# A change to a kernel

A Trainium2 kernel in raw Bass. Each change is traced through the code before it is run; then its result is given, and at the end why.

## The inputs

From the reference program:

~~~python
D_MODEL = 2048
BATCH = 1
SEQ = 256
DEPTH = 1
CONV_WIDTH = D_MODEL // 2
CONV_K = 3
HEAD_DIM = 128
ATTN_WIDTH = D_MODEL // 2
N_HEADS = ATTN_WIDTH // HEAD_DIM
D_FF = 4 * D_MODEL
BLOCK_Q = 128
EPS = 1e-6
SPLIT_SIZES = (CONV_WIDTH, CONV_WIDTH, CONV_WIDTH,
               ATTN_WIDTH, ATTN_WIDTH, ATTN_WIDTH,
               N_HEADS, D_MODEL, D_MODEL)
IN_COLS = sum(SPLIT_SIZES)
SPLIT_POINTS = tuple(int(v) for v in np.cumsum(SPLIT_SIZES)[:-1])
ATTN_WIDTH_2 = D_MODEL // 2
ATTN_HEAD_DIM = 128
N_ATTN_HEADS = ATTN_WIDTH_2 // ATTN_HEAD_DIM
SSM_WIDTH = D_MODEL - ATTN_WIDTH_2
SSM_HEAD_DIM = 64
N_SSM_HEADS = SSM_WIDTH // SSM_HEAD_DIM
N_SSM_GROUPS = 2
SSM_HEADS_PER_GROUP = N_SSM_HEADS // N_SSM_GROUPS
D_STATE = 128
SSM_CONV = 4
SSM_CHUNK = 256
SSM_CONV_CH = SSM_WIDTH + 2 * N_SSM_GROUPS * D_STATE
MOBA_BLOCK = 256
MOBA_TOPK = 3
MOBA_Q_CHUNK = 32
REL_BUCKETS = 32
REL_MAX_DIST = 128
FFN_DIM = 5632
FFN_CONV = 3
_drawn_inputs = setup_inputs
def setup_inputs(seed=0):
    out = dict(first_inputs(seed))
    for name, value in second_inputs(seed + 1).items():
        if name != "x":
            out[name + "_2"] = value
    return out
def setup_inputs(seed=0):
    import zlib
    import numpy as np
    out = dict(_drawn_inputs(seed))
    spreads = {}
    factors = {'g_mix': 2.786,
     'b_gate': 8.0,
     'g_mlp': 3.231,
     'g_final': 2.797,
     'b_ada_2': 3.964,
     'norm_mix_g_2': 3.108,
     'rel_bias_2': 3.818,
     'attn_norm_g_2': 5.19,
     'conv_ssm_b_2': 32.357,
     'd_skip_2': 196.433,
     'ssm_norm_g_2': 5.956,
     'norm_ffn_g_2': 3.938,
     'conv_ffn_b_2': 21.662}
    for name, (base, spread) in spreads.items():
        noise = np.random.default_rng([zlib.crc32(name.encode()), seed]).standard_normal(out[name].shape)
        drawn = base * np.exp(spread * noise) if base else spread * noise
        out[name] = __import__('jax').numpy.asarray(drawn.astype(out[name].dtype))
    for name, factor in factors.items():
        out[name] = (out[name] * factor).astype(out[name].dtype)
    return out
~~~

## The kernel

This version passes the check below. Parts that the changes do not touch are left out, as marked.

~~~python
from collections import namedtuple
from contextlib import ExitStack
import numpy as np
import concourse.bass as bass
from concourse import mybir
from concourse.alu_op_type import AluOpType as ALU
F32 = mybir.dt.float32
F32R = mybir.dt.float32r
ACT = mybir.ActivationFunctionType
AX_X = mybir.AxisListType.X
P = 128
T = 256
D = 2048
NC = D // P
EPS = 1e-6
FAR = -1e30
N_HEADS = 8
# ... lines 18 to 32 left out
REL_W = 384
VEC_SIZES = [("g_mix", 16), ("g_mlp", 16), ("b_gate", 32), ("conv_w", 24), ("b_f", 8), ("g_final", 16),
             ("b_ada", 96), ("g_mix2", 16), ("g_attn", 8), ("ssm_w", 48), ("ssm_b", 12),
             ("dt_bias", 16), ("a_log", 16), ("d_skip", 8), ("g_ssm", 8), ("g_ffn", 16),
             ("ffn_w", 264), ("ffn_b", 88), ("g_out", 16)]
VEC_AT, _n = {}, 0
for _name, _size in VEC_SIZES:
# ... lines 40 to 46 stand in the diff
          ("ff", FF_GROUPS * GROUP1), ("in2", 24), ("in2_conv", CONV_CH), ("in2_z", 8), ("out2", 16),
          ("ffn", FFN_GROUPS * GROUP2)]
PAIR0, _n = {}, 0
for _name, _size in STREAM:
    PAIR0[_name] = _n
    _n += _size // 2
ADA0 = {"gate": 0, "conv_in": 10, "v": 26, "qk": 32, "mix": 48, "ff": 64}
# ... lines 54 to 57 left out
OUT_PARTS = [(0, 4), (4, 4), (8, 4), (12, 2), (14, 2)]
Z_BLOCKS = 44
CREDIT = 4
Tiles = namedtuple("Tiles", "qs vtok prob probT dec0 dec1")
def build(nc, t):
# ... lines 63 to 70 stand in the diff
                sems[name] = ctx.enter_context(nc.semaphore(name.replace(".", "_")))
            return sems[name]
        U = nc.alloc_sbuf_tensor_at("U", [P, NC, 2 * T], F32R, offset=base)
        G = nc.alloc_sbuf_tensor_at("G", [P, NC, 2, T], F32, offset=base)
        Z = nc.alloc_sbuf_tensor_at("Z", [P, Z_BLOCKS, T], F32, offset=base + NC * 2 * T * 4)
        B = nc.alloc_sbuf_tensor_at("B", [P, NC, 2 * T], F32R, offset=base + NC * 2 * T * 4)
        X = sb("X", [P, NC, T])
        H = sb("H", [P, NC, 2 * T], F32R)
# ... lines 79 to 84 left out
        con = sb("con", [P, CONST_N])
# ... lines 86 to 89 left out
        scratch = sb("scratch", [P, 3072])
        small = sb("small", [P, 496])
# ... lines 92 to 99 left out
        wf_raw = scratch[:, 2816:2944].rearrange("p (k n) -> p k n", k=NC)
        wdt_raw = scratch[:, 2560:2816].rearrange("p (k n) -> p k n", k=NC)
        rel = sb("rel", [REL_BUCKETS + 1, 8])
        relhot = Z[0:REL_BUCKETS + 1, 36:38, :].rearrange("p a t -> p (a t)")[:, 0:REL_W]
        relrow = Z[0:8, 38:40, :].rearrange("p a t -> p (a t)")[:, 0:REL_W]
        bank = [ctx.enter_context(nc.psum_tensor(f"bank{i}", [P, 512], F32)) for i in range(8)]
        std = bank[4][:, T:2 * T]
# ... lines 107 to 115 stand in the diff
        def work(i):
            return scratch[:, i * T:(i + 1) * T]
        half = [work(0), work(1)]
        total = [work(2), work(3)]
        gate_total = [work(2), work(6)]
        wide = [work(4), work(5)]
        narrow_rows = scratch[0:32, 1024:1536]
        conv = [work(6), work(7)]
        half2 = [work(8), work(9)]
        sig = [work(10), work(11)]
        c_sigs = [scratch[:, 1024:2048], scratch[:, 2048:3072]]
# ... lines 127 to 134 stand in the diff
        relb = pair_at(idle, 3328, T)
        ssm_w = pair_at(idle, 3840, 384)
        cbm = pair_at(idle, 4608, 384)
        xd = idle[:, 5376:7424]
# ... lines 139 to 150 left out
        def piece(sp, pair, s, tiles, tile_pair, first=False):
            if not first:
                sp.wait_ge(sem("w_split"), 4 * pair + s + 1)
            cols = tiles.shape[2]
# ... lines 155 to 164 left out
        def cast_high0(act, A, slot):
            act.wait_ge(sem("w_landed%d" % slot), 16)
            A(w_hi[:, slot, :], w_raw[:, slot, :], ACT.Copy).then_inc(sem("w_high"), 1)
# ... lines 168 to 175 left out
        def _(sp):
# ... lines 177 to 186 left out
            sp.dma_start(con[:, :], t["consts"]).then_inc(sem("con_landed"), 16)
            sp.dma_start(wdt_raw[:, :, :], t["w_dt"]).then_inc(sem("wdt_landed"), 16)
            sp.dma_start(rel[0:REL_BUCKETS, :], t["rel_bias"]).then_inc(sem("con_landed"), 16)
            stream(sp, PAIR0["gate"] + 1, 7, t["w_gate"], 1)
            stream(sp, PAIR0["conv_in"], PAIR0["gate2"] - PAIR0["conv_in"], t["w_z"], 0)
            stream(sp, PAIR0["gate2"], 8, t["w_gate"], 8)
            stream(sp, PAIR0["branch"], 8, t["w_branch"], 0)
            stream(sp, PAIR0["mix"], 8, t["w_mix"], 0)
            sp.wait_ge(sem("branch.operand"), 8 + N_HEADS)
# ... lines 196 to 209 left out
        def _(pe):
            def mm(out, lhsT, rhs, start, stop):
                return nc.tensor.matmul(out, lhsT, rhs, start=start, stop=stop, skip_group_check=True)
            def unit(pair, par, buf, chunks, operand=None, operand_base=0, two_banks=False, between=None):
                cut = FIRST_CHUNKS if chunks == NC else (chunks + 1) // 2
                pe.wait_ge(sem("bank_read"), 2 * pair + par + 1)
                for h, (k0, n) in enumerate(((0, cut), (cut, chunks - cut))):
                    if h and between:
                        between()
                    pe.wait_ge(sem("w_split"), CREDIT + 4 * pair + 2 * par + h + 1)
                    dst = bank[2 * h + par] if two_banks else bank[par]
                    def high(c):
                        start = c == 0 and (h == 0 or two_banks)
                        return mm(dst[:, :], w_hi[:, 2 * par + h, c * P:(c + 1) * P], buf[:, k0 + c, :], start, False)
                    def low(c):
                        stop = c == n - 1 and (h == 1 or two_banks)
                        return mm(dst[:, T:2 * T], w_lo[:, 2 * par + h, c * P:(c + 1) * P], buf[:, k0 + c, 0:T], False, stop)
                    for c in range(n):
                        if par == 0 and operand and c % 2 == 0:
                            pe.wait_ge(sem(operand), operand_base + k0 + min(c + 2, n))
                        if c % 2 == 0:
                            high(c)
                            end = low(c)
                        else:
                            low(c)
                            end = high(c)
                    end.then_inc(sem("piece_used"), 1)
            def pair_of_units(pair, *args, **kwargs):
                for par in range(2):
                    unit(pair, par, *args, **kwargs)
            def pair_high_first(pair, operand_base):
                for par in range(2):
                    pe.wait_ge(sem("bank_read"), 2 * pair + par + 1)
                for k in range(NC):
# ... lines 244 to 247 left out
                    for par in range(2):
                        mm(bank[par][:, 0:T], w_hi[:, 2 * par + h, lhs], H[:, k, 0:T], k == 0, False)
                        mm(bank[par][:, T:2 * T], w_lo[:, 2 * par + h, lhs], H[:, k, 0:T], False, False)
                for k in range(NC):
                    h, lhs = k // FIRST_CHUNKS, slice(k % FIRST_CHUNKS * P, (k % FIRST_CHUNKS + 1) * P)
                    pe.wait_ge(sem("h_ready"), operand_base + k + 1)
                    for par in range(2):
                        end = mm(bank[par][:, T:2 * T], w_hi[:, 2 * par + h, lhs], H[:, k, T:2 * T], False, k == NC - 1)
# ... lines 256 to 259 left out
            def sum_squares(name, source=None):
# ... lines 261 to 267 left out
                mm(out[:, 0:T], ones[:, :], squares, True, True).then_inc(sem("norm.summed"), 1)
            pair_of_units(PAIR0["gate"], H, NC, "h_ready", CHUNKS["h1"])
            pair_of_units(PAIR0["gate"] + 1, H, NC)
            pe.wait_ge(sem("ones_ready"), 1)
            sum_squares("n1")
            for b in range(2):
                last = mm(bank[6][:, b:b + 1], ss[:, b * P:(b + 1) * P], ones[:, 0:1], b == 0, True)
            last.then_inc(sem("n1.tok"), 1)
            with pe.Fori(2, 8) as i:
                pair_of_units(PAIR0["gate"] + i, H, NC)
            def narrow(w, rows, nth):
                pe.wait_ge(sem("wn_split"), nth)
                for k in range(NC):
                    last = mm(bank[5][0:rows, :], w[:, k, :], H[:, k, :], k == 0, k == NC - 1)
                last.then_inc(sem("soft.rows"), 1)
            def turn_narrow(heads, nth):
                pe.wait_ge(sem("soft.copied"), nth)
                pe.wait_ge(sem("sel_ready"), 2)
                sel = small[0:2 * heads, SEL_AT[heads]:SEL_AT[heads] + heads]
                for b in range(2):
                    out = bank[4][:, b * heads:(b + 1) * heads]
                    mm(out, narrow_rows[0:2 * heads, b * P:(b + 1) * P], sel, b == 0, False)
                    last = mm(out, narrow_rows[0:heads, T + b * P:T + (b + 1) * P], sel[0:heads, :], False, True)
                last.then_inc(sem("soft.logits"), 1)
            narrow(wf, 16, 1)
            pair_of_units(PAIR0["conv_in"], H, NC)
# ... lines 294 to 304 stand in the diff
                    if h >= 2:
                        pe.wait_ge(sem(name + ".exps"), 2 * h - 2)
                    q, k = tl.qs[h % 2], zb(k0 + k_step * h)
# ... lines 308 to 318 stand in the diff
                        last = mm(s[:, 128:384], flip, relb[h % 2], False, True)
                    last.then_inc(sem(name + ".scores"), 1)
                    v = zb(v0 + h)
                    if h >= 2:
                        pe.wait_ge(sem(name + ".v_copied"), h - 1)
                    for b in range(2):
                        last = nc.tensor.transpose(bank[4 + h % 2][:, b * P:(b + 1) * P], v[:, b * P:(b + 1) * P], ident)
                    last.then_inc(sem(name + ".v_turned"), 1)
                def turn_probs(h):
# ... lines 328 to 330 left out
                    for b in range(3):
                        last = nc.tensor.transpose(bank[6][:, b * P:(b + 1) * P], tl.prob[h % 2][:, b * P:(b + 1) * P], ident)
                    last.then_inc(sem(name + ".p_turned"), 1)
                def mix(h):
                    pe.wait_ge(sem(name + ".v_copied"), h + 1)
                    pe.wait_ge(sem(name + ".p_copied"), h + 1)
                    if h:
                        pe.wait_ge(sem(out_sem), out0 + h)
                    mm(bank[7][:, 0:256], tl.vtok[h % 2][:, 0:128], tl.probT[h % 2][:, 0:256], True, False)
# ... lines 340 to 345 stand in the diff
                        scores(h + 1)
                    turn_probs(h)
# ... lines 348 to 354 stand in the diff
            with pe.Fori(0, 8) as i:
                pair_of_units(PAIR0["mix"] + i, U, NC, "merged")
            unit(PAIR0["ff"], 0, H, NC, "h_ready", CHUNKS["h2"])
            sum_squares("n2")
            unit(PAIR0["ff"], 1, H, NC)
            def ff1(g, first=0):
                with pe.Fori(first, 8) as i:
                    pair_of_units(PAIR0["ff"] + 16 * g + i, H, NC)
            def ff2(g):
                with pe.Fori(0, 8) as i:
                    pair_of_units(PAIR0["ff"] + 16 * g + 8 + i, U, NC, "ff.u_ready", 16 * g)
# ... lines 366 to 371 left out
            pe.wait_ge(sem("con_landed"), 32)
            pe.wait_ge(sem("rel_ones"), 1)
            mm(bank[6][0:8, 0:REL_W], rel[:, :], relhot, True, True).then_inc(sem("rel_made"), 1)
# ... lines 375 to 377 left out
            with pe.Fori(1, 6) as i:
                pair_of_units(PAIR0["in2"] + i, H, NC)
            narrow(wdt, 32, 2)
            pair_of_units(PAIR0["in2"] + 6, H, NC)
            turn_narrow(16, 2)
            with pe.Fori(7, 12) as i:
                pair_of_units(PAIR0["in2"] + i, H, NC)
            attention("at2", at2, 1, 8, 16, False, lambda h, par: unit(PAIR0["in2_conv"] + h, par, H, NC), "at2.out", 0)
            def z_unit(u):
                unit(PAIR0["in2_z"] + u // 2, u % 2, H, NC)
            pe.wait_ge(sem("in2_conv.out"), CONV_CH)
            for grp in range(2):
                b_, c_ = zb(40 + grp), zb(42 + grp)
                mm(bank[2 + grp][:, 0:256], b_[:, 0:128], c_, True, False)
                mm(bank[2 + grp][:, 256:384], b_[:, 128:256], c_[:, 128:256], False, True).then_inc(sem("cb_ready"), 1)
            for n in range(4):
# ... lines 394 to 398 left out
                for j in range(4):
                    last = nc.tensor.transpose(bank[4 + n % 2][:, j * P:(j + 1) * P],
                                               zb(32 + 4 * q + j)[:, b * P:(b + 1) * P], ident)
                last.then_inc(sem("xs_turned"), 1)
            def decays(h):
                pe.wait_ge(sem("ssm.decay_ready"), 2 * h + 2)
# ... lines 405 to 409 left out
                mm(s[:, 0:256], GT, at2.dec0[h % 2], True, False)
                mm(s[:, 128:256], ones[:, :], at2.dec1[h % 2], False, False)
                mm(s[:, 256:384], GT, at2.dec1[h % 2], False, True).then_inc(sem("ssm.decays"), 1)
            def outputs(h):
                j, rows = h // 2, 64 * (h % 2)
# ... lines 415 to 417 left out
                o = bank[6 + j % 2][rows:rows + 64, 0:256]
                o2 = bank[6 + j % 2][rows:rows + 64, 128:256]
                w = ssm_w[h % 2]
                mm(o, xd[:, h * 64:(h + 1) * 64], w[:, 0:256], True, False)
                mm(o2, xd[:, 1024 + h * 64:1024 + (h + 1) * 64], w[:, 256:384], False, True).then_inc(sem("ssm.out"), 1)
# ... lines 423 to 450 left out
        def _(act):
            A = nc.scalar.activation
            def cast_high(pair, par, h):
# ... lines 454 to 456 left out
                A(w_hi[:, slot, :], w_raw[:, slot, :], ACT.Copy).then_inc(sem("w_high"), 1)
            def load_sqrt():
                A(small[:, 16:17], epsb[:, 0:1], ACT.Sqrt)
            def load_sigmoid():
                A(small[:, 16:17], V("g_mix"), ACT.Sigmoid)
            def load_ada(chunk, slot):
                act.wait_ge(sem("ada_acc"), chunk)
                act.dma_start(ada_w[:, slot, :], t["w_ada"][bass.ds(chunk, 1)].rearrange("a p c -> (a p) c"))\
                    .then_inc(sem("ada_landed%d" % slot), 16)
            def take_half(pair, par, scale=1.0):
                act.wait_ge(sem("piece_used"), CREDIT + 4 * pair + 2 * par + 2)
                A(half[par], bank[par][:, T:2 * T], ACT.Copy, scale=scale).then_inc(sem("halves"), 1)
            def root(name, count=D, src=bank[4], eps=0):
                act.wait_ge(sem("norm.summed"), NTH[name])
# ... lines 471 to 477 left out
            def first_chunks(i):
                act.wait_ge(sem("x_landed%d" % i), 16)
                for k in range(4 * i, 4 * i + 4):
                    A(H[:, k, 0:T], X[:, k, :], ACT.Copy, scale=V("g_mix", k)).then_inc(sem("h_high"), 1)
# ... lines 482 to 492 left out
            def plain(pair, par, chunk=None, ahead=True):
                take_half(pair, par)
                cast_high(pair + 1, par, 0)
                cast_high(pair + 1, par, 1)
                if chunk is not None and ahead:
                    load_ada(chunk + 2, par)
            for par in range(2):
                plain(PAIR0["gate"], par)
                square(2 * par)
                square(2 * par + 1)
            for par in range(2):
                plain(PAIR0["gate"] + 1, par)
            root("n1")
            act.wait_ge(sem("n1.tok"), 1)
            A(small[:, 0:2], bank[6][:, 0:2], ACT.Sqrt, bias=epsb[:, 0:1], scale=1.0 / D).then_inc(sem("n1.stdtok"), 1)
            act.wait_ge(sem("vec_landed"), 16)
            act.wait_ge(sem("ada_credit"), 1)
            load_ada(ADA0["gate"], 0)
            load_ada(ADA0["gate"] + 1, 1)
            c_sigmoid(0)
            act.wait_ge(sem("wf_landed"), 16)
            A(wf[:, :, 0:8], wf_raw, ACT.Copy).then_inc(sem("wn_high"), 1)
            for par in range(2):
                plain(PAIR0["gate"] + 2, par)
            with act.Fori(0, 5) as i:
                for par in range(2):
                    plain(PAIR0["gate"] + 3 + i, par, ADA0["gate"] + 2 * i + par)
            def copy_narrow(rows, nth):
                act.wait_ge(sem("soft.rows"), nth)
                A(narrow_rows[0:rows, :], bank[5][0:rows, :], ACT.Copy).then_inc(sem("soft.copied"), 1)
            copy_narrow(16, 1)
            act.wait_ge(sem("wdt_landed"), 16)
            A(wdt[:, :, 0:16], wdt_raw, ACT.Copy).then_inc(sem("wn_high"), 1)
            for i in range(2):
                for par in range(2):
                    plain(PAIR0["conv_in"] + i, par, ADA0["conv_in"] + 2 * i + par)
                    if 2 * i + par == 2:
                        act.wait_ge(sem("soft.nabs"), 1)
# ... lines 531 to 539 stand in the diff
                    act.wait_ge(sem("conv_mul.y"), 2 * i + par + 1)
                    act.sem_inc(sem("wait_over"), 1)
                    A(ob(B, 2 * i + par, 0), wide[par], ACT.Copy).then_inc(sem("conv_mul.high"), 1)
            with act.Fori(0, 3) as i:
                for par in range(2):
                    plain(PAIR0["v"] + i, par, ADA0["v"] + 2 * i + par)
            for par in range(2):
                plain(PAIR0["v"] + 3, par)
# ... lines 548 to 556 stand in the diff
                    A(tl.qs[h % 2], zb(q0 + q_step * h), ACT.Copy, scale=HEAD_SCALE).then_inc(sem(name + ".q_scaled"), 1)
                def copy_values(h):
                    act.wait_ge(sem(name + ".v_turned"), h + 1)
                    if h >= 2:
                        act.wait_ge(sem(name + ".mixed"), h - 1)
                    A(tl.vtok[h % 2], bank[4 + h % 2][:, 0:256], ACT.Copy).then_inc(sem(name + ".v_copied"), 1)
                def exps(h):
                    act.wait_ge(sem(name + ".maxes"), 2 * h + 2)
                    if h >= 2:
                        act.wait_ge(sem(name + ".p_turned"), h - 1)
                    for b, (lo, up) in enumerate(((0, 128), (128, 384))):
                        c = 128 + 2 * h + b
                        A(tl.prob[h % 2][:, lo:up], bank[2 + h % 2][:, lo:up], ACT.Exp, bias=small[:, c:c + 1],
                          accum_out=small[:, c + 16:c + 17]).then_inc(sem(name + ".exps"), 1)
                def copy_probs(h):
                    act.wait_ge(sem(name + ".p_turned"), h + 1)
                    if h >= 2:
                        act.wait_ge(sem(name + ".mixed"), h - 1)
                    A(tl.probT[h % 2], bank[6][:, 0:384], ACT.Copy).then_inc(sem(name + ".p_copied"), 1)
                def high(h):
                    act.wait_ge(sem(name + ".mixed"), h + 1)
                    if out_high:
                        A(ob(B, 8 + h, 0), bank[7][:, 0:256], ACT.Copy).then_inc(sem(name + ".high"), 1)
# ... lines 580 to 585 stand in the diff
                    if h + 1 < N_HEADS:
                        scale_q(h + 1)
                    if h:
                        high(h - 1)
                    fill(h, 0)
                    if h + 1 < N_HEADS:
                        copy_values(h + 1)
                    copy_probs(h)
                    if h + 1 < N_HEADS:
# ... lines 595 to 603 stand in the diff
            load_sigmoid()
            with act.Fori(0, 8) as i:
                for par in range(2):
                    pair, m = PAIR0["branch"] + i, 2 * i + par
                    act.wait_ge(sem("branch.gated"), 2 * m + 2)
# ... lines 609 to 611 left out
                    A(half[par], bank[par][:, T:2 * T], ACT.Copy).then_inc(sem("halves_b"), 1)
                    A(half2[par], bank[2 + par][:, T:2 * T], ACT.Copy).then_inc(sem("halves_b"), 1)
# ... lines 614 to 617 left out
                    A(ob(U, m, 0), conv[par], ACT.Copy).then_inc(sem("merged_high"), 1)
            c_sigmoid(1)
            with act.Fori(0, 8) as i:
                for par in range(2):
# ... lines 622 to 626 left out
                    A(ob(H, m, 0), xb(m), ACT.Copy, scale=V("g_mlp", m)).then_inc(sem("h_high"), 1)
                    A(wide[par], xb(m), ACT.Square).then_inc(sem("mix.squared"), 1)
                    load_ada(ADA0["mix"] + m + 2, par)
# ... lines 630 to 638 left out
            def ff2_unit(pair, par, m, block, chunk, squares=False, last=False):
                if last:
                    cast_high(pair + 1, par, 0)
                take_half(pair, par)
                if not last:
# ... lines 644 to 649 left out
                if last:
# ... lines 651 to 653 left out
            def ff_group(g, final):
                pair = PAIR0["ff"] + 16 * g
                with act.Fori(0, 8) as i:
                    for par in range(2):
                        ff1_unit(pair + i, par, 16 * g + 2 * i + par, 2 * i + par, ADA0["ff"] + 32 * g + 2 * i + par)
                with act.Fori(0, 7 if final else 8) as i:
                    for par in range(2):
                        ff2_unit(pair + 8 + i, par, 16 * g + 2 * i + par, 2 * i + par, ADA0["ff"] + 32 * g + 16 + 2 * i + par, final)
# ... lines 662 to 667 left out
            for k in range(NC):
                act.wait_ge(sem("normed"), k + 1)
                A(H[:, k, 0:T], zb(16 + k), ACT.Identity, bias=mod[:, k:k + 1]).then_inc(sem("h_high"), 1)
# ... lines 671 to 675 left out
            for i in range(6, 8):
                for par in range(2):
                    plain(PAIR0["in2"] + i, par)
                    if i == 7 and par == 0:
                        A(small[:, 480:496], V("a_log", 0, 16), ACT.Exp).then_inc(sem("a_exp"), 1)
                        act.wait_ge(sem("soft.nabs"), 2)
                        A(small[:, 224:256], small[:, 256:288], ACT.Exp).then_inc(sem("soft.exp"), 1)
                        act.wait_ge(sem("soft.exp"), 2)
                        A(small[:, 288:320], small[:, 224:256], ACT.Ln, bias=1.0).then_inc(sem("soft.ln"), 1)
# ... lines 685 to 693 left out
            def z_sigmoid(grp):
                act.wait_ge(sem("bank_read"), 2 + 2 * PAIR0["in2_z"] + 4 * grp + 4)
                A(adaf[:, 1024 * grp:1024 * grp + 1024], zb(24 + 4 * grp, 4), ACT.Sigmoid).then_inc(sem("z_sig"), 1)
            def norm_high(k):
                act.wait_ge(sem("normed"), NC + k + 1)
                A(H[:, k, 0:T], work(4 + k % 4), ACT.Copy).then_inc(sem("h_high"), 1)
# ... lines 700 to 707 left out
            for h in range(SSM_HEADS):
# ... lines 709 to 711 left out
                A(at2.prob[h % 2], bank[2 + h % 2][:, 0:384], ACT.Exp).then_inc(sem("ssm.exp"), 1)
# ... lines 713 to 729 left out
            def gated_unit(name, pair, par, m, block, gate, squares, ahead=True, last=False):
# ... lines 731 to 736 left out
                if squares:
                    act.wait_ge(sem(name + ".x"), m + 1)
                    A(wide[par], xb(block), ACT.Square).then_inc(sem(name + ".squared"), 1)
                    if name == "down":
                        A(zb(block), xb(block), ACT.Copy, scale=V("g_out", block)).then_inc(sem("down.gained"), 1)
# ... lines 742 to 749 left out
            for k in range(NC):
                act.wait_ge(sem("normed"), 2 * NC + k + 1)
                A(H[:, k, 0:T], zb(16 + k), ACT.Identity, bias=mod[:, 48 + k:49 + k]).then_inc(sem("h_high"), 1)
            def ffn_group(g, final):
                pair = PAIR0["ffn"] + 19 * g
                load_sigmoid()
                with act.Fori(0, FFN_BLOCKS) as i:
# ... lines 757 to 764 left out
                    A(ob(U, i, 0), wide[0], ACT.Copy).then_inc(sem("u_high"), 1)
# ... lines 766 to 780 left out
        def _(dve):
            v = nc.vector
            TT, STT, TS = v.tensor_tensor, v.scalar_tensor_tensor, v.tensor_scalar
            links = [0]
            def link(ins):
                links[0] += 1
                ins.then_inc(sem("dve_link"), 1)
                dve.wait_ge(sem("dve_link"), links[0])
# ... lines 789 to 801 left out
            def add_ada(chunk, row, par):
                dve.wait_ge(sem("ada_landed%d" % par), turn_value(chunk, par))
                STT(ada_w[:, par, :], ada_w[:, par, :], 1.0, c_rows[row], ALU.mult, ALU.mult,
                    accum_out=ada_sum[:, bass.ds(chunk, 1)]).then_inc(sem("ada_acc"), 1)
# ... lines 806 to 821 left out
            dve.sem_inc(sem("ada_acc"), 1)
            dve.sem_inc(sem("ada_credit"), 1)
            dve.wait_ge(sem("gain_landed"), 16)
            def first_low(i):
                dve.wait_ge(sem("w_high"), i + 1)
                TT(w_lo[:, i, :], w_raw[:, i, :], w_hi[:, i, :].bitcast(F32), ALU.subtract).then_inc(sem("w_split"), 1)
            for i in range(4):
                for k in range(4 * i, 4 * i + 4):
                    dve.wait_ge(sem("h_high"), k + 1)
                    STT(H[:, k, T:2 * T], X[:, k, :], V("g_mix", k), H[:, k, 0:T].bitcast(F32), ALU.mult, ALU.subtract)\
# ... lines 832 to 848 left out
            def add_squares(n, size, other):
                dve.wait_ge(sem("x_squares"), n)
                link(TT(zb(0, size), zb(0, size), zb(other, size), ALU.add))
# ... lines 852 to 865 left out
            TT(first_gates, first_gates, R[:, :].unsqueeze(1).to_broadcast([P, 4, T]), ALU.mult)\
                .then_inc(sem("gate.out"), 4)
            link(TT(R_squared, R[:, :], R[:, :], ALU.mult))
# ... lines 869 to 871 left out
            link(v.reciprocal(small[:, 2:4], small[:, 0:2]))
            dve.wait_ge(sem("wn_high"), 1)
            TT(wf[:, :, 8:16], wf_raw, wf[:, :, 0:8].bitcast(F32), ALU.subtract).then_inc(sem("wn_split"), 1)
            silu_row(0)
            with dve.Fori(0, 5) as i:
                for par in range(2):
                    plain_normed("gate", PAIR0["gate"] + 3 + i, par, flat(G[:, bass.ds(i + 3, 1), par, :]),
                                 ADA0["gate"] + 2 * i + par)
            y, nabs, l = small[:, 48:64], small[:, 80:96], small[:, 96:112]
            logf = small[:, 112:128]
            def conv_in_unit(i, par):
                m = 2 * i + par
                plain_normed("conv_in", PAIR0["conv_in"] + i, par, zb(m), ADA0["conv_in"] + m,
                             scale=R_squared if par else R[:, :])
            dve.wait_ge(sem("con_landed"), 32)
            for heads in (8, 16):
# ... lines 888 to 893 stand in the diff
                conv_in_unit(0, par)
            dve.wait_ge(sem("soft.logits"), 1)
            for b in range(2):
                s = slice(8 * b, 8 * b + 8)
                link(STT(y[:, s], bank[4][:, s], small[:, 2 + b:3 + b], V("b_f", 0, 8), ALU.mult, ALU.add))
            STT(nabs, y, -1.0, y, ALU.mult, ALU.min).then_inc(sem("soft.nabs"), 1)
            for par in range(2):
# ... lines 901 to 909 stand in the diff
                    n = add_halves(pair, par, total[par])
                    split_low(pair + 1, par, 0)
                    dve.wait_ge(sem("bank_read"), n)
                    TT(total[par], total[par], zb(2 * m + 1), ALU.mult).then_inc(sem("conv_mul.u"), 1)
                    dve.wait_ge(sem("conv_mul.u"), m + 1)
                    u = total[par]
                    TS(conv[par], u, V("conv_w", 16 + m), None, ALU.mult).then_inc(sem("tap"), 1)
# ... lines 917 to 926 left out
                    TT(ob(B, m, 1), wide[par], ob(B, m, 0).bitcast(F32), ALU.subtract).then_inc(sem("branch.operand"), 1)
            with dve.Fori(0, 3) as i:
                for par in range(2):
                    m = 2 * i + par
                    plain_normed("v", PAIR0["v"] + i, par, zb(32 + m), ADA0["v"] + m)
            for par in range(2):
                plain_normed("v", PAIR0["v"] + 3, par, zb(38 + par))
            with dve.Fori(0, 8) as i:
                for par in range(2):
                    m = 2 * i + par
                    plain_normed("qk", PAIR0["qk"] + i, par, zb(16 + m), ADA0["qk"] + m)
            def decay_operands(name, tl, h, a0, a1):
                TS(tl.dec0[h % 2], LEO, a0, None, ALU.mult).then_inc(sem(name + ".decay_ready"), 1)
                TS(tl.dec1[h % 2], LE, a1, None, ALU.mult).then_inc(sem(name + ".decay_ready"), 1)
            def attention(name, tl, decay, fill, out_sem):
                def maxes(h):
                    dve.wait_ge(sem(name + ".scores"), h + 1)
                    for b, (lo, up) in enumerate(((0, 128), (128, 384))):
# ... lines 945 to 952 stand in the diff
                    link(v.reciprocal(small[:, c + 16:c + 18], small[:, c:c + 2]))
                    for b, (lo, up) in enumerate(((0, 128), (128, 384))):
                        TS(tl.prob[h % 2][:, lo:up], tl.prob[h % 2][:, lo:up], small[:, c + 16 + b:c + 17 + b], None, ALU.mult)\
                            .then_inc(sem(name + ".probs"), 1)
                def finish(h):
                    if decay:
                        dve.wait_ge(sem(name + ".high"), h + 1)
                        TT(ob(B, 8 + h, 1), bank[7][:, 0:256], ob(B, 8 + h, 0).bitcast(F32), ALU.subtract)\
                            .then_inc(sem(out_sem), 1)
                    else:
                        dve.wait_ge(sem(name + ".squared"), h + 1)
                        v.tensor_copy(zb(h), bank[7][:, 0:256]).then_inc(sem(out_sem), 1)
                        if h:
                            dve.wait_ge(sem("na.ss"), h)
# ... lines 967 to 975 stand in the diff
                    if h:
                        finish(h - 1)
                    fill(h, 0)
                    if h + 1 < N_HEADS:
                        maxes(h + 1)
                        normalise(h + 1)
                    fill(h, 1)
                finish(N_HEADS - 1)
            dve.wait_ge(sem("con_landed"), 32)
            attention("at1", at1, True, lambda h, par: plain_normed(
                "gate", PAIR0["gate2"] + h, par, flat(G[:, 8 + h:9 + h, par, :]), total=gate_total), "branch.operand")
            dve.sem_inc(sem("branch.gated"), 4)
            with dve.Fori(0, 8) as i:
                for par in range(2):
                    pair, m = PAIR0["branch"] + i, 2 * i + par
                    dve.wait_ge(sem("halves_b"), 2 * m + 2)
                    TT(total[par], bank[par][:, 0:T], half[par], ALU.add).then_inc(sem("branch.sum"), 1)
# ... lines 993 to 995 left out
                    dve.wait_ge(sem("branch.sum"), m + 1)
                    dve.wait_ge(sem("bank_read"), 2 + 2 * pair + par + 1)
                    TT(total[par], total[par], sig[par], ALU.mult).then_inc(sem("branch.gated"), 1)
                    TT(conv[par], conv[par], wide[par], ALU.mult).then_inc(sem("branch.gated"), 1)
                    dve.wait_ge(sem("branch.gated"), 4 + 2 * m + 2)
# ... lines 1001 to 1003 left out
                    TT(ob(U, m, 1), conv[par], ob(U, m, 0).bitcast(F32), ALU.subtract).then_inc(sem("merged"), 1)
# ... lines 1005 to 1018 left out
            with dve.Fori(0, 8) as i:
                for par in range(2):
                    pair, m = PAIR0["mix"] + i, 2 * i + par
                    add_ada(ADA0["mix"] + m, 0, par)
# ... lines 1023 to 1029 left out
                    STT(ob(H, m, 1), xb(m), V("g_mlp", m), ob(H, m, 0).bitcast(F32), ALU.mult, ALU.subtract)\
# ... lines 1031 to 1034 left out
            def ff_group(g, final):
                pair = PAIR0["ff"] + 16 * g
                with dve.Fori(0, 8) as i:
                    for par in range(2):
                        u = 2 * i + par
                        m = 16 * g + u
                        add_ada(ADA0["ff"] + 32 * g + u, int(g > 0), par)
# ... lines 1042 to 1046 left out
                        TT(ob(U, u, 1), conv[par], ob(U, u, 0).bitcast(F32), ALU.subtract).then_inc(sem("ff.u_ready"), 1)
# ... lines 1048 to 1081 left out
            dve.wait_ge(sem("ada_acc"), 1 + 2 * ADA_BLOCKS)
# ... lines 1083 to 1089 left out
            def modulated(gain, shift, chunks, normed):
                for k in range(NC):
                    STT(zb(16 + k), xb(k), gain[:, k:k + 1], R[:, :], ALU.mult, ALU.mult).then_inc(sem("normed"), 1)
                for k in range(NC):
                    dve.wait_ge(sem("h_high"), chunks + k + 1)
                    dve.wait_ge(sem("normed"), normed + k + 1)
                    STT(H[:, k, T:2 * T], zb(16 + k), mod[:, shift + k:shift + k + 1], H[:, k, 0:T].bitcast(F32),
                        ALU.add, ALU.subtract).then_inc(sem("h_ready"), 1)
# ... lines 1098 to 1137 left out
            def conv_unit(pair, par, m):
# ... lines 1139 to 1142 left out
                TS(conv[par], u, V("ssm_w", 36 + m), V("ssm_b", m), ALU.mult, ALU.add).then_inc(sem("tap"), 1)
# ... lines 1144 to 1159 left out
            dve.wait_ge(sem("na.ss"), N_HEADS)
# ... lines 1161 to 1181 left out
            def low_chunk(k):
                dve.wait_ge(sem("h_high"), CHUNKS["h4"] + k + 1)
                dve.wait_ge(sem("normed"), NC + k + 1)
                TT(H[:, k, T:2 * T], work(4 + k % 4), H[:, k, 0:T].bitcast(F32), ALU.subtract).then_inc(sem("h_ready"), 1)
# ... lines 1186 to 1188 left out
            for n in range(4):
# ... lines 1190 to 1199 left out
                TT(out, src, d_.unsqueeze(2).to_broadcast([P, 8, 64]), ALU.mult).then_inc(sem("xdt_ready"), 1)
            dve.wait_ge(sem("cb_masked"), 2)
            for h in range(SSM_HEADS):
# ... lines 1203 to 1205 left out
                TT(ssm_w[h % 2], at2.prob[h % 2], cbm[h // 8], ALU.mult).then_inc(sem("ssm.weights"), 1)
# ... lines 1207 to 1268 left out
            def ffn_conv(pair, par, m, n):
                dve.wait_ge(sem("bank_read"), n)
                u = total[par]
                TS(conv[par], u, V("ffn_w", 176 + m), V("ffn_b", m), ALU.mult, ALU.add).then_inc(sem("tap"), 1)
# ... lines 1273 to 1278 left out
            def ffn_group(g, final):
                pair = PAIR0["ffn"] + 19 * g
                with dve.Fori(0, FFN_BLOCKS) as i:
# ... lines 1282 to 1296 left out
                    TT(ob(U, i, 1), wide[0], ob(U, i, 0).bitcast(F32), ALU.subtract).then_inc(sem("ffn.u_ready"), 1)
# ... lines 1298 to 1317 left out
        def _(pool):
# ... lines 1319 to 1321 left out
            for h in range(N_HEADS):
                if h >= 2:
                    pool.wait_ge(sem("at2.scores"), h - 1)
                rows = bass.AP(t["rel_rows"].tensor, h * REL_W, [[1, P], [1, 256]])
                pool.dma_start(relb[h % 2], rows).then_inc(sem("relb_landed%d" % (h % 2)), 16)
def make_constants():
    t_ = np.arange(P)
    ident = np.eye(P)
# ... lines 1330 to 1333 left out
    con = np.concatenate([ident, le, one, le, one, gt, causal, 0 * one, causal, ident[:, ::-1]], 1)
# ... lines 1335 to 1402 left out
def kernel(**a):
# ... lines 1404 to 1412 left out
    t["rel_rows"] = nc.dram_tensor("rel_rows", (N_HEADS, REL_W), F32, kind="Internal").ap()
# ... lines 1414 to 1417 left out
~~~

## The check

Each version is built for the chip and then run in the instruction-level simulator with its race detector on. The run must end, and the outputs must be finite and agree with the reference within bounds. A version can fail by a data race, a semaphore race, a deadlock, NaN or inf, wrong values, a read of memory that it has not written, or a refusal by the build. The simulator fills memory that was never written with NaN and refuses most reads of bytes that still belong to an earlier tile.

## Change 1, to the kernel above

~~~diff
--- before.py
+++ after.py
@@ -40,7 +40,7 @@
     VEC_AT[_name] = _n
     _n += _size
 VEC_N = _n
-IDENT_AT, LEOL_AT, ONEGT_AT, MASK_AT, FLIP_AT, CONST_N = 0, 128, 512, 768, 1152, 1280
+IDENT_AT, LEOL_AT, SPARE_AT, MASK_AT, FLIP_AT, CONST_N = 0, 128, 512, 768, 1152, 1280
 GROUP1 = 2 * FF_BLOCKS
 GROUP2 = 2 * FFN_BLOCKS + NC
 STREAM = [("gate", 16), ("conv_in", 16), ("conv_mul", 8), ("v", 8), ("qk", 16), ("gate2", 16), ("branch", 16), ("mix", 16),
@@ -63,8 +63,12 @@
     with ExitStack() as ctx:
         base = (nc.sbuf_base + 31) // 32 * 32
         ctx.enter_context(nc.sbuf_tensor("arena", [P, NC * 2 * T + Z_BLOCKS * T + 8], F32))
+        placed = {}
         def sb(name, shape, dt=F32):
+            placed[name] = (nc.sbuf_base + 31) // 32 * 32
             return ctx.enter_context(nc.sbuf_tensor(name, shape, dt))
+        def rounded(name, shape, over, at):
+            return nc.alloc_sbuf_tensor_at(name, shape, F32R, offset=placed[over] + 4 * at)
         sems = {}
         def sem(name):
             if name not in sems:
@@ -107,9 +111,9 @@
         ident = con[:, IDENT_AT:IDENT_AT + P]
         LEOL = con[:, LEOL_AT:LEOL_AT + 384]
         LEO, LE = LEOL[:, 0:256], LEOL[:, 0:128]
-        ONEGT = con[:, ONEGT_AT:ONEGT_AT + 256]
-        GT = ONEGT[:, 128:256]
+        GT = con[:, SPARE_AT + P:SPARE_AT + 2 * P]
         MASK = con[:, MASK_AT:MASK_AT + 384]
+        ident_r, MASK_r = rounded("ident_r", [P, P], "con", SPARE_AT), rounded("mask_r", [P, 384], "con", MASK_AT)
         flip = con[:, FLIP_AT:FLIP_AT + P]
         def V(name, i=0, n=1):
             return vec[:, bass.ds(VEC_AT[name] + i, n)]
@@ -127,8 +131,11 @@
         adaf = ada_w[:, :, :].rearrange("p a b -> p (a b)")
         def pair_at(area, col, size):
             return [area[:, col:col + size], area[:, col + size:col + 2 * size]]
-        at1 = Tiles(qs=pair_at(adaf, 768, T), vtok=pair_at(adaf, 1280, T), prob=pair_at(scratch, 2048, 384),
-                    probT=pair_at(scratch, 768, 384), dec0=pair_at(adaf, 0, 256), dec1=pair_at(adaf, 512, 128))
+        at1 = Tiles(qs=pair_at(scratch, 1792, T), vtok=pair_at(adaf, 1280, T), prob=pair_at(adaf, 0, 384),
+                    probT=pair_at(scratch, 768, 384), dec0=None, dec1=None)
+        log_cols = scratch[:, 2944:3024].rearrange("p (b n) -> p b n", b=2)
+        decay_rows = rounded("decay_rows", [40, 384], "scratch", 2560)
+        decay_pick = rounded("decay_pick", [40, 8], "small", 440)
         idle = G[:, :, :, :].rearrange("p a b t -> p (a b t)")
         at2 = Tiles(qs=pair_at(idle, 0, T), vtok=pair_at(idle, 512, T), prob=pair_at(idle, 1024, 384),
                     probT=pair_at(idle, 1792, 384), dec0=pair_at(idle, 2560, 256), dec1=pair_at(idle, 3072, 128))
@@ -294,11 +301,15 @@
             turn_narrow(8, 1)
             with pe.Fori(1, 8) as i:
                 pair_of_units(PAIR0["conv_in"] + i, H, NC)
+            pe.wait_ge(sem("f.log_cols"), 2)
+            mm(bank[5][0:40, 0:128], log_cols[:, 0, :], LE, True, False)
+            mm(bank[5][0:40, 128:384], log_cols[:, 0, :], LEO, False, False)
+            mm(bank[5][0:40, 256:384], log_cols[:, 1, :], LE, False, True).then_inc(sem("f.summed"), 1)
             with pe.Fori(0, 8) as i:
                 pair_of_units(PAIR0["conv_mul"] + i, H, NC)
-            with pe.Fori(0, 8) as i:
+            with pe.Fori(0, 7) as i:
                 pair_of_units(PAIR0["qk"] + i, H, NC)
-            def attention(name, tl, k_step, k0, v0, decay, fill, out_sem, out0):
+            def attention(name, tl, k_step, k0, v0, decay, fill, out_sem, out0, ahead=None):
                 def scores(h):
                     s = bank[2 + h % 2]
                     pe.wait_ge(sem(name + ".q_scaled"), h + 1)
@@ -308,11 +319,10 @@
                     mm(s[:, 0:128], q[:, 0:128], k[:, 0:128], True, False)
                     mm(s[:, 128:384], q[:, 128:256], k, False, False)
                     if decay:
-                        pe.wait_ge(sem(name + ".decay_ready"), 2 * h + 2)
-                        mm(s[:, 0:128], tl.dec0[h % 2][:, 0:128], GT, False, False)
-                        mm(s[:, 128:256], tl.dec0[h % 2][:, 128:256], GT, False, False)
-                        mm(s[:, 128:384], tl.dec1[h % 2], ONEGT, False, False)
-                        last = mm(s[:, 0:384], ident, MASK, False, True)
+                        pe.wait_ge(sem("con_rounded"), 2)
+                        pe.wait_ge(sem("f.rows"), 1)
+                        mm(s[:, 0:384], decay_pick[:, h:h + 1].to_broadcast([40, P]), decay_rows[:, :], False, False)
+                        last = mm(s[:, 0:384], ident_r[:, :], MASK_r[:, :], False, True)
                     else:
                         pe.wait_ge(sem("relb_landed%d" % (h % 2)), 16 * (h // 2 + 1))
                         mm(s[:, 0:128], flip, relb[h % 2][:, 128:256], False, False)
@@ -340,6 +350,8 @@
                     mm(bank[7][:, 128:256], tl.vtok[h % 2][:, 128:256], tl.probT[h % 2][:, 256:384], False, True)\
                         .then_inc(sem(name + ".mixed"), 1)
                 scores(0)
+                if ahead:
+                    ahead()
                 for h in range(N_HEADS):
                     fill(h, 0)
                     if h + 1 < N_HEADS:
@@ -348,7 +360,8 @@
                     fill(h, 1)
                     mix(h)
             pe.wait_ge(sem("con_landed"), 32)
-            attention("at1", at1, 2, 17, 32, True, lambda h, par: unit(PAIR0["gate2"] + h, par, H, NC), "branch.operand", 8)
+            attention("at1", at1, 2, 17, 32, True, lambda h, par: unit(PAIR0["gate2"] + h, par, H, NC), "branch.operand", 8,
+                      ahead=lambda: pair_of_units(PAIR0["qk"] + 7, H, NC))
             pair_of_units(PAIR0["branch"], B, NC, "branch.operand", two_banks=True)
             with pe.Fori(1, 8) as i:
                 pair_of_units(PAIR0["branch"] + i, B, NC, two_banks=True)
@@ -531,9 +544,15 @@
                         A(small[:, 64:80], small[:, 80:96], ACT.Exp).then_inc(sem("soft.exp"), 1)
                         act.wait_ge(sem("soft.exp"), 1)
                         A(small[:, 96:112], small[:, 64:80], ACT.Ln, bias=1.0).then_inc(sem("soft.ln"), 1)
+            act.wait_ge(sem("con_landed"), 32)
+            act.wait_ge(sem("sel_ready"), 4)
+            A(ident_r[:, :], ident, ACT.Copy).then_inc(sem("con_rounded"), 1)
+            A(MASK_r[:, :], MASK, ACT.Copy).then_inc(sem("con_rounded"), 1)
             with act.Fori(2, 8) as i:
                 for par in range(2):
                     plain(PAIR0["conv_in"] + i, par, ADA0["conv_in"] + 2 * i + par)
+            act.wait_ge(sem("f.summed"), 1)
+            A(decay_rows[:, :], bank[5][0:40, 0:384], ACT.Copy).then_inc(sem("f.rows_high"), 1)
             with act.Fori(0, 4) as i:
                 for par in range(2):
                     plain(PAIR0["conv_mul"] + i, par)
@@ -548,9 +567,7 @@
             with act.Fori(0, 7) as i:
                 for par in range(2):
                     plain(PAIR0["qk"] + i, par, ADA0["qk"] + 2 * i + par)
-            for par in range(2):
-                plain(PAIR0["qk"] + 7, par, ADA0["qk"] + 14 + par, ahead=False)
-            def attention(name, tl, q0, q_step, out_high, fill):
+            def attention(name, tl, q0, q_step, out_high, fill, ahead=None):
                 def scale_q(h):
                     if h >= 2:
                         act.wait_ge(sem(name + ".scores"), h - 1)
@@ -580,6 +597,8 @@
                     else:
                         A(zb(8 + h), bank[7][:, 0:256], ACT.Square).then_inc(sem(name + ".squared"), 1)
                 scale_q(0)
+                if ahead:
+                    ahead()
                 copy_values(0)
                 exps(0)
                 for h in range(N_HEADS):
@@ -595,9 +614,14 @@
                         exps(h + 1)
                     fill(h, 1)
                 high(N_HEADS - 1)
-            act.wait_ge(sem("qk.out"), 16)
+            def last_keys():
+                for par in range(2):
+                    plain(PAIR0["qk"] + 7, par, ADA0["qk"] + 14 + par, ahead=False)
+                act.wait_ge(sem("ada_acc"), 1 + ADA0["qk"] + 16)
+                act.wait_ge(sem("qk.out"), 16)
+            act.wait_ge(sem("qk.out"), 2)
             act.wait_ge(sem("v.out"), 8)
-            attention("at1", at1, 16, 2, True, lambda h, par: plain(PAIR0["gate2"] + h, par))
+            attention("at1", at1, 16, 2, True, lambda h, par: plain(PAIR0["gate2"] + h, par), ahead=last_keys)
             load_c_row(act, 1)
             load_ada(ADA0["mix"], 0)
             load_ada(ADA0["mix"] + 1, 1)
@@ -888,6 +912,8 @@
                 at = SEL_AT[heads]
                 TT(small[0:2 * heads, at:at + heads], ident[0:2 * heads, 0:heads], ident[0:2 * heads, heads:2 * heads], ALU.add)\
                     .then_inc(sem("sel_ready"), 1)
+            TS(decay_pick[0:32, :], ident[0:32, 0:8], -1.0, None, ALU.mult).then_inc(sem("sel_ready"), 1)
+            TS(decay_pick[32:40, :], ident[32:40, 32:40], -1.0, None, ALU.mult).then_inc(sem("sel_ready"), 1)
             dve.wait_ge(sem("wn_high"), 2)
             TT(wdt[:, :, 16:32], wdt_raw, wdt[:, :, 0:16].bitcast(F32), ALU.subtract).then_inc(sem("wn_split"), 1)
             for par in range(2):
@@ -901,9 +927,15 @@
                 conv_in_unit(1, par)
             dve.wait_ge(sem("soft.ln"), 1)
             link(STT(logf, y, 0.0, l, ALU.min, ALU.subtract))
+            link(v.memset(log_cols, 0.0))
+            for at in (0, 32):
+                v.tensor_copy(log_cols[:, :, at:at + 8], logf.rearrange("p (b h) -> p b h", b=2)).then_inc(sem("f.log_cols"), 1)
             with dve.Fori(2, 8) as i:
                 for par in range(2):
                     conv_in_unit(i, par)
+            dve.wait_ge(sem("f.rows_high"), 1)
+            TT(decay_rows[32:40, :], bank[5][32:40, 0:384], decay_rows[32:40, :].bitcast(F32), ALU.subtract)\
+                .then_inc(sem("f.rows"), 1)
             with dve.Fori(0, 4) as i:
                 for par in range(2):
                     pair, m = PAIR0["conv_mul"] + i, 2 * i + par
@@ -945,8 +977,6 @@
                         c = 128 + 2 * h + b
                         v.tensor_reduce(small[:, c:c + 1], bank[2 + h % 2][:, lo:up], AX_X, ALU.max, negate=True)\
                             .then_inc(sem(name + ".maxes"), 1)
-                    if decay and h + 2 < N_HEADS:
-                        decay_operands(name, tl, h + 2, logf[:, h + 2:h + 3], logf[:, 8 + h + 2:9 + h + 2])
                 def normalise(h):
                     dve.wait_ge(sem(name + ".exps"), 2 * h + 2)
                     c = 144 + 2 * h
@@ -967,9 +997,6 @@
                             TT(ss[:, :], ss[:, :], zb(8 + h), ALU.add).then_inc(sem("na.ss"), 1)
                         else:
                             v.tensor_copy(ss[:, :], zb(8)).then_inc(sem("na.ss"), 1)
-                if decay:
-                    for h in range(2):
-                        decay_operands(name, tl, h, logf[:, h:h + 1], logf[:, 8 + h:9 + h])
                 maxes(0)
                 normalise(0)
                 for h in range(N_HEADS):
~~~

### Trace

**1. Hunks in order.**
- `ONEGT_AT` becomes `SPARE_AT` (512).
- `placed` and `rounded` alias F32R tensors over existing ones.
- `GT` is now con 640:768. `ident_r` lies over con 512:640 and `MASK_r` over con 768:1152.
- at1 buffers: `qs` scratch 1792:2304, `prob` adaf 0:768, no dec tiles. New: `log_cols` scratch 2944:3024, `decay_rows` scratch 2560:2944 on 40 partitions, `decay_pick` small 440:448.
- PE: three matmuls into bank 5 (`f.log_cols`, `f.summed`); the qk loop ends at 7; `ahead` runs after `scores(0)`; two F32R matmuls replace four decay matmuls and the mask matmul.
- ACT: `con_rounded` copies, the `decay_rows` copy, qk pair 7 moved into `last_keys`, first `qk.out` wait 2.
- DVE: two `decay_pick` writes, `log_cols`, the low part of `decay_rows`; at1's decay operands go.

**2. Algebra.** The old term was the sum of logf over k < j <= q. The new one adds only -cum(k). The difference, cum(q), is constant along a score row, so softmax removes it. `maxes` runs on the new scores, so exp keeps its bound.

**3. Bank 5 sums.** `LE` is the first block of `LEOL`, and `LEO` is le followed by one. Columns 0:128 take `log_cols[:, 0]` with LE: keys 0..127. Columns 128:384 take LEO: cum for keys 0..127, then block 0's total. Columns 256:384 add `log_cols[:, 1]` with LE. These match the score columns 0:128 (queries 0..127) and 128:384 (queries 128..255 over 256 keys).

Flags are True, False, False. The first clears the bank's bits over two quadrants (40 partitions), the second finds clear bits and overwrites, the third accumulates, as the Trainium skill's PSUM page states.

**4. Does row picking match?** `log_cols` has 40 columns per block; `at` = 0 and 32 put head h in rows h and 32+h, and the memset fills the rest with zeros. ACT writes rounded rows 0:40. DVE replaces rows 32:40 by bank minus rounded value. `decay_pick` rows 0:32 hold -ident[0:32, 0:8], so rows 8..31 are zero; rows 32:40 hold -ident[32:40, 32:40]. For h = 0, 3 and 7 the product is -(high+low) of that head, broadcast over 128 query columns. All 40 rows are written, so the fill value is never multiplied.

**5. Legality.** Both new score matmuls have F32R on both sides, partitions start at 0, and N = 384 fits a bank. `decay_pick`, `decay_rows`, `ident_r` and `MASK_r` are each written by an instruction under the F32R name, with rounding. The stationary step of 0 is an ordinary free-dim pattern. The low-part TT has one PSUM and one SBUF input, both at partition 32. `rounded` relies on `placed` equalling the address `sbuf_tensor` picks. Line `base` uses the same formula for the arena, but there an 8-word margin exists. Widths shown for con, scratch and small (5120, 12288, 1984 bytes) are multiples of 32. The allocator's own alignment is not printed, so this is a residual risk.

**6. Do the con overwrites hurt a reader?** ACT waits `con_landed` 32 before both copies. Con 512:640 was `ONEGT`'s ones half, whose printed users are all removed; `GT` is untouched, and SSM decays use GT and `ones`. `MASK_r` is an in-place copy, and PE waits `con_rounded` 2 before reading either alias.

**7. Order for bank 5 and scratch 2560.** The earlier user, `copy_narrow(16, 1)`, gives `soft.copied`, then `soft.logits`, then DVE's chain to `f.log_cols`, which PE awaits at 2. DVE's `wdt_raw` subtract stands earlier on that queue, and `wf_raw` was consumed before `wn_split` 1, so ACT's write of `decay_rows` after `f.summed` has no reader left. `logf` and the memset are each followed by `link`, so the same-engine reads are fenced. ACT reads bank 5, DVE reads it after `f.rows_high`, and PE waits `f.rows` inside `scores(0)`; the next write is `scores(1)`. `decay_pick` reaches PE through `sel_ready` 4, then `con_rounded`. `turn_narrow` waits `sel_ready` 2, met by the first two of four DVE increments in queue order.

**8. Could the new order deadlock?** ACT finishes qk pairs 0..6, waits `qk.out` 2, and DVE can deliver it from unit pair 0. `scale_q(0)` lets PE run `scores(0)`, then qk pair 7, whose pieces ACT cast in pair 6. ACT's `last_keys` takes the halves and casts gate2; DVE's loop still covers i = 7 and then reaches `maxes(0)`. The `f.summed` cycle is also open: DVE makes `log_cols` before conv_in pair 2, and PE sums after pair 7.

**9. Head 0 data and later heads.** Units 0 and 1 are zb(16) and zb(17), q and k of head 0, hence wait 2 suffices. V is covered by ACT's kept `v.out` 8, carried by `q_scaled`. `scale_q(1)` comes after `qk.out` 16, so heads 1..7 have all their rows.

**10. Does early attention tread on qk scratch?** qk uses halves at 0:512 and totals at 512:1024. `scale_q(0)` writes 1792:2048, formerly `conv[1]`, whose DVE users precede `qk.out` 2. `probT` at 768 is written only after `qk.out` 16. gate2 totals are 512:768 and 1536:1792, clear of `qs`. Banks 2 to 4 are not used by qk units. Unprinted conv_mul lines may use scratch; nothing printed places `sig` there before the branch.

**11. `prob` in the ada slot.** `exps(0)` writes adaf 0:384. Initial credit 1 plus 48 chunks gives 49, and `1 + ADA0["qk"] + 16` is 49. ACT loads in qk pair 6 reach chunk 47, and `ahead=False` adds none, so slots are drained. The later `load_ada(ADA0["mix"], 0)` follows `high(7)`, which waits `mixed` 8, after the last transpose. The same wait covers `qs` and `decay_rows` before the branch reuses them.

**12. Weighing.** No fault was found. The riskiest access is `prob` over the DMA landing slot, closed by `act.wait_ge(sem("ada_acc"), 1 + ADA0["qk"] + 16)`. What remains open is the `placed` alignment, conv_mul's scratch use and unprinted users of small 440:448. The forecast is a pass.

Verdict before the run: it passes the check (chance of passing: 81 in 100).

### Result

The version passed the check. It also gave the right result on a Trainium2 chip.

## Why change 1 passed

A near version read memory that it had not written, or went out of bounds:

~~~text
RuntimeError: Attempt to read data for sbuf tensor con (id: 18) accessed memory that's potentially conflicting with
  - ident_r_53 (line 71, 
~~~

From that version to this one:

~~~diff
--- before.py
+++ after.py
@@ -41,5 +41,5 @@
     _n += _size
 VEC_N = _n
-IDENT_AT, LEOL_AT, ONEGT_AT, MASK_AT, FLIP_AT, CONST_N = 0, 128, 512, 768, 1152, 1280
+IDENT_AT, LEOL_AT, SPARE_AT, MASK_AT, FLIP_AT, CONST_N = 0, 128, 512, 768, 1152, 1280
 GROUP1 = 2 * FF_BLOCKS
 GROUP2 = 2 * FFN_BLOCKS + NC
@@ -112,8 +112,7 @@
         LEOL = con[:, LEOL_AT:LEOL_AT + 384]
         LEO, LE = LEOL[:, 0:256], LEOL[:, 0:128]
-        ONEGT = con[:, ONEGT_AT:ONEGT_AT + 256]
-        GT = ONEGT[:, 128:256]
+        GT = con[:, SPARE_AT + P:SPARE_AT + 2 * P]
         MASK = con[:, MASK_AT:MASK_AT + 384]
-        ident_r, MASK_r = rounded("ident_r", [P, P], "con", IDENT_AT), rounded("mask_r", [P, 384], "con", MASK_AT)
+        ident_r, MASK_r = rounded("ident_r", [P, P], "con", SPARE_AT), rounded("mask_r", [P, 384], "con", MASK_AT)
         flip = con[:, FLIP_AT:FLIP_AT + P]
         def V(name, i=0, n=1):
~~~

The easiest place to break was the F32R alias over `con`. `A(ident_r[:, :], ident, ACT.Copy)` writes through a second tensor, and `ident` itself is still read under `con` afterwards, for instance by the transposes of `v` and of `tl.prob[h % 2]`.

The line that keeps it right is `rounded("ident_r", [P, P], "con", SPARE_AT)`. It puts the copy on con 512:640. Those columns were the ones half of `ONEGT`, whose only printed reader, the old decay matmul, is removed. `GT` keeps con 640:768, untouched.

The near version used `IDENT_AT`, so `ident_r` lay on con 0:128. Its message says a read of `con` touched memory potentially conflicting with `ident_r_53`. The reader is not named; a later transpose with `ident` is likely.

The deciding rule comes from the message and the stated check: most reads under one tensor of bytes last written through another are refused. `MASK_r` may stay on its source because the only printed read of `MASK` is the copy that makes it.

An identity of zeros and ones would probably survive rounding unchanged, so the near version's harm on a chip is doubtful; not run.

The trace in hindsight. The forecast was right. Step 6 decided it: it places the overwrite on the former ones half of `ONEGT`, with all printed users removed, and names `MASK_r` as an in-place copy. It did not say that `ident` must stay readable under `con`, which is what the near version broke.

One step is false in a detail: step 1 says that two F32R matmuls replace four decay matmuls and the mask matmul, but the diff removes three decay matmuls and the mask matmul. The forecast does not rest on that count. Recounted: con 512:640, 640:768 and 768:1152; `1 + ADA0["qk"] + 16` = 49; the last chunk loaded in qk pair 6 is 32 + 13 + 2 = 47.

Steps 5, 10 and 12 left doubts resting on unprinted lines: `placed` alignment, conv_mul's scratch use, and small 440:448. The passing run and the right chip result show no fault from these.

To carry over. When a change lays a second tensor of another dtype over part of an existing one, list every later read under the old name. This checker refuses most reads under the old name of columns that the alias has written, unless they are first written again under the old name.
